# A change to a kernel

A Trainium2 kernel in Tile. Each change is traced through the code before it is run; then its result is given, and at the end why.

## The inputs

From the reference program:

~~~python
D_MODEL = 1024
BATCH = 1
SEQ = 256
DEPTH = 1
MEM_LEN = 256
MIX_WIDTH = 768
N_BRANCHES = 3
RNN_BLOCKS = 8
RNN_BLOCK = MIX_WIDTH // RNN_BLOCKS
RNN_CONV = 4
LRU_C = 8.0
GLA_HEADS = 4
GLA_DK = MIX_WIDTH // 2 // GLA_HEADS
GLA_DV = MIX_WIDTH // GLA_HEADS
GLA_LOW_RANK = 16
GLA_NORMALIZER = 16.0
GLA_CHUNK = 64
MEM_HEADS = 4
MEM_HEAD_DIM = MIX_WIDTH // MEM_HEADS
D_FF = 3 * D_MODEL
FFN_CONV = 3
EPS = 1e-6
IN_SPLITS = (MIX_WIDTH, GLA_HEADS * GLA_DK, GLA_HEADS * GLA_DK, GLA_HEADS * GLA_DV,
             GLA_HEADS * GLA_DV, GLA_LOW_RANK, MEM_HEADS * MEM_HEAD_DIM, N_BRANCHES * D_MODEL)
N_IN = sum(IN_SPLITS)
ATTN_HEADS = 6
ATTN_HEAD_DIM = 64
ATTN_WIDTH = ATTN_HEADS * ATTN_HEAD_DIM
MOBA_BLOCK = 256
MOBA_TOPK = 3
MOBA_QUERY_CHUNK = 64
SSD_HEADS = 6
SSD_HEAD_DIM = 64
SSD_WIDTH = SSD_HEADS * SSD_HEAD_DIM
SSD_GROUPS = 2
SSD_STATE = 128
SSD_CONV = 4
SSD_CHUNK = 128
XBC_WIDTH = SSD_WIDTH + 2 * SSD_GROUPS * SSD_STATE
POOL_WINDOWS = (2, 4, 8, 16)
def setup_inputs(seed=0):
    out = dict(first_inputs(seed))
    for name, value in second_inputs(seed + 1).items():
        if name != "x":
            out[name + "_2"] = value
    return out
def setup_inputs(seed=0):
    import zlib
    import numpy as np
    out = dict(_drawn_inputs(seed))
    spreads = {}
    factors = {'norm_mix': 2.878,
     'rg_b_a': 64.0,
     'rg_b_x': 64.0,
     'gla_b_decay': 8.0,
     'gla_norm': 6.715,
     'mem_norm': 8.0,
     'norm_ffn': 8.668,
     'ffn_conv_b': 26.43,
     'conv_b_2': 3.969,
     'rnn_conv_b': 8.0}
    for name, (base, spread) in spreads.items():
        noise = np.random.default_rng([zlib.crc32(name.encode()), seed]).standard_normal(out[name].shape)
        drawn = base * np.exp(spread * noise) if base else spread * noise
        out[name] = __import__('jax').numpy.asarray(drawn.astype(out[name].dtype))
    for name, factor in factors.items():
        out[name] = (out[name] * factor).astype(out[name].dtype)
    return out
~~~

## The kernel

This version passes the check below. Parts that the changes do not touch are left out, as marked.

~~~python
from contextlib import ExitStack
import numpy as np
import concourse.bass as bass
import concourse.tile as tile
from concourse import mybir
from concourse._compat import with_exitstack
F32 = mybir.dt.float32
F32R = mybir.dt.float32r
U32 = mybir.dt.uint32
I32 = mybir.dt.int32
AF = mybir.ActivationFunctionType
ALU = mybir.AluOpType
AX = mybir.AxisListType
P = 128
D = 1024
S = 256
KT = D // P
MIX = 768
MT = MIX // P
DK = 96
DV = 192
NH = 4
DFF = 3072
NF = DFF // P
FF2 = 2816
NF2 = FF2 // P
EPS = 1e-6
PAR_COLS = [
# ... lines 29 to 36 left out
POFF = {}
# ... lines 38 to 41 left out
NPAR = _o
CST_COLS = [("ident", 128), ("tri", 128), ("gmask", 128)]
COFF = {}
# ... lines 45 to 48 left out
NCST = _o
NCST2 = 128 + 512 + 256
RG_PAIRS = [(g * 3 + a, g * 3 + b) for g in range(2)
            for a, b in ((0, 0), (1, 0), (0, 1), (1, 1), (2, 1), (1, 2), (2, 2))]
BR_ORDER = (2, 0, 1)
IN2_ORDER = ("xbc3", "qk2_0", "xbc0", "qk2_1", "xbc1", "qk2_2", "vz0", "xbc2", "vz1", "pool", "vz2")
LAG = 3
def ffn_plan(up, dn, nf):
    plan = []
    for m in range(nf):
        plan.append((f"{up}{m}", KT, 256))
        if m % 2 == 1 and m // 2 >= LAG - 1:
            plan.append((f"{dn}{m // 2 - LAG + 1}", 2, 1024))
    return plan + [(f"{dn}{c}", 2, 1024) for c in range(nf // 2 - LAG + 1, nf // 2)]
# ... lines 63 to 85 left out
WOFF, WTOT = wplan()
# ... lines 87 to 89 left out
def build(ctx: ExitStack, tc: tile.TileContext, ins: dict, out: bass.AP, taps=None):
    nc = tc.nc
    act, dve, pool, pe = nc.scalar, nc.vector, nc.gpsimd, nc.tensor
    W = ins["w"]
    wrp = ctx.enter_context(tc.tile_pool(name="wrp", bufs=3))
    whp = ctx.enter_context(tc.tile_pool(name="whp", bufs=5))
    wlp = ctx.enter_context(tc.tile_pool(name="wlp", bufs=5))
    cp = ctx.enter_context(tc.tile_pool(name="cp", bufs=1))
    sp = ctx.enter_context(tc.tile_pool(name="sp", bufs=1))
    tp = ctx.enter_context(tc.tile_pool(name="tp", bufs=6))
    sm = ctx.enter_context(tc.tile_pool(name="sm", bufs=1))
    psp = ctx.enter_context(tc.tile_pool(name="psp", bufs=4, space=bass.MemoryType.PSUM))
    aup = ctx.enter_context(tc.tile_pool(name="aup", bufs=4, space=bass.MemoryType.PSUM))
    cnt = [0]
    def uid(p):
        cnt[0] += 1
        return f"{p}_{cnt[0]}"
    def t2(shape=None, dt=F32):
        return tp.tile(shape or [P, 512], dt, tag="t2", name=uid("t2"))
    def slot(tag, shape, dt=F32):
        return sp.tile(shape, dt, tag=tag, name=uid(tag))
    def small(shape):
        n = uid("sm")
        return sm.tile(shape, F32, tag=n, name=n)
    def bank(shape=None):
        return psp.tile(shape or [P, 2, 256], F32, tag="ps", name=uid("ps"))
    def aux(shape=None):
        return aup.tile(shape or [P, 2, 256], F32, tag="aux", name=uid("aux"))
    def tap(name, ap):
        if taps is not None and name in taps:
            nc.gpsimd.dma_start(taps[name], ap)
    def split(dst_h, dst_l, src, scale=None):
        if scale is None:
            act.activation(dst_h, src, AF.Copy)
            dve.tensor_tensor(dst_l, src, dst_h.bitcast(F32), op=ALU.subtract)
        else:
            act.activation(dst_h, src, AF.Identity, scale=scale)
            dve.scalar_tensor_tensor(dst_l, src, scale, dst_h.bitcast(F32),
                                     op0=ALU.mult, op1=ALU.subtract)
# ... lines 129 to 132 left out
    AHEAD = 3
    def emit_half(parts=1, between=None):
# ... lines 135 to 139 left out
        if i == 0:
            raws[name] = wrp.tile([P, 2048], F32, tag="raw", name=uid("raw"))
            if parts == 1:
                nc.sync.dma_start(raws[name][:, :n], src)
        raw = raws[name]
        wh = whp.tile([P, 1024], F32R, tag="wh", name=uid("wh"))
        wl = wlp.tile([P, 1024], F32R, tag="wl", name=uid("wl"))
# ... lines 147 to 157 left out
    def load_w(name, i):
        q = halves.index((name, i))
        while nxt[0] < min(q + AHEAD + 1, len(halves)):
            emit_half()
        return loaded.pop((name, i))
    def mm3(o, lh, ll, rh, rl, start, stop, skip=False):
        pe.matmul(o, lh, rh, start=start, stop=False, skip_group_check=skip)
        pe.matmul(o, lh, rl, start=False, stop=False, skip_group_check=skip)
        pe.matmul(o, ll, rh, start=False, stop=stop, skip_group_check=skip)
    def chunk_T(name, x, nk=KT, nm=2):
        ps = bank()
        for i in range(2):
            wh, wl = load_w(name, i)
            for m in range(nm):
                c = slice(m * P, (m + 1) * P)
                for k in range(nk // 2):
                    kk = i * (nk // 2) + k
                    mm3(ps[:, m, :], wh[:, k, c], wl[:, k, c], x[0][:, kk, :], x[1][:, kk, :],
                        kk == 0 and m == 0, kk == nk - 1, skip=True)
        return ps
    def chunk_tok(name, x, nk=KT):
        ps = bank()
        for i in range(2):
            wh, wl = load_w(name, i)
            for t in range(2):
                c = slice(t * P, (t + 1) * P)
                for k in range(nk // 2):
                    kk = i * (nk // 2) + k
                    mm3(ps[:, t, :], x[0][:, kk, c], x[1][:, kk, c], wh[:, k, :], wl[:, k, :],
                        kk == 0 and t == 0, kk == nk - 1, skip=True)
        return ps
    ones = cp.tile([P, P], F32, name="ones")
    dve.memset(ones, 1.0)
    par = cp.tile([P, NPAR], F32, name="par")
    nc.scalar.dma_start(par[:, :16], ins["par"][:, :16])
    warm = cp.tile([P, 1], F32, name="warm")
    act.activation(warm, ones[:, 0:1], AF.Identity)
    wps = aup.tile([P, P], F32, tag="aux", name="wps")
    for _ in range(12):
        pe.matmul(wps, ones, ones, start=True, stop=True)
    memr = slot("R1", [P, KT, S])
    xT = slot("R0", [P, KT, S])
    cst = cp.tile([P, NCST], F32, name="cst")
    def pv(name, i=0, n=1, rows=P):
        o, c = POFF[name]
        return par[:rows, o + i:o + i + n]
    def cv(name):
        o, c = COFF[name]
        return cst[:, o:o + c]
    ident, tri = cv("ident"), cv("tri")
    class Ssq:
        def __init__(self, scales=None):
            self.acc = None
            self.scales = scales
        def add(self, pair, src):
            sq = t2()
            if self.scales is None:
                act.activation(sq, src, AF.Square)
            else:
                for i in range(2):
                    act.activation(sq[:, i * 256:(i + 1) * 256], src[:, i * 256:(i + 1) * 256],
                                   AF.Square, scale=self.scales(2 * pair + i))
            if self.acc is None:
                self.acc = sq
            else:
                pool.tensor_tensor(self.acc, self.acc, sq, op=ALU.add)
            if pair == 3:
                pool.tensor_tensor(self.acc[:, :256], self.acc[:, :256], self.acc[:, 256:], op=ALU.add)
        def total(self):
            ps = aux([P, 2])
            for t in range(2):
                pe.matmul(ps[:, t:t + 1], self.acc[:, t * P:(t + 1) * P], ones[:, 0:1],
                          start=True, stop=True)
            return ps
    def wide(tag, rows=P):
        return sm.tile([rows, 256], F32, tag=tag, name=uid(tag))
    def mean_eps(src, n, dst=None):
        v = dst if dst is not None else small(src.shape)
        dve.tensor_scalar(v, src, 1.0 / n, EPS, op0=ALU.mult, op1=ALU.add)
        return v
    def rsqrt(v):
        y, h, t = small(v.shape), small(v.shape), small(v.shape)
        dve.tensor_scalar(y.bitcast(I32), v.bitcast(I32), -0.5, 1597463007.0, op0=ALU.mult, op1=ALU.add)
        dve.tensor_tensor(h, y, y, op=ALU.mult)
        dve.tensor_tensor(h, h, v, op=ALU.mult)
        dve.tensor_scalar(h, h, -0.5, 1.5, op0=ALU.mult, op1=ALU.add)
        dve.tensor_tensor(y, y, h, op=ALU.mult)
        dve.tensor_tensor(h, y, y, op=ALU.mult)
        dve.tensor_tensor(h, h, v, op=ALU.mult)
        dve.tensor_scalar(t, h, 0.375, -1.25, op0=ALU.mult, op1=ALU.add)
        dve.tensor_tensor(t, t, h, op=ALU.mult)
        dve.scalar_tensor_tensor(y, t, 1.875, y, op0=ALU.add, op1=ALU.mult)
        return y
    def widen(r, tag):
        ps = aux([P, 256])
        for t in range(2):
            pe.matmul(ps[:, t * P:(t + 1) * P], r[:, t:t + 1].to_broadcast([P, P]), ident,
                      start=True, stop=True)
        w = wide(tag)
        act.activation(w, ps, AF.Copy)
        return w
    def bc2(bc):
        return bc[:, None, :].to_broadcast([P, 2, 256])
    def flat(ap):
        return ap.rearrange("p a b -> p (a b)")
# ... lines 263 to 265 left out
    def mem_part(i):
        nc.sync.dma_start(memr[:, 2 * i:2 * i + 2, :], ins["memT"][:, 2 * i:2 * i + 2, :])
        for k in (2 * i, 2 * i + 1):
            split(mh[:, k, :], ml[:, k, :], memr[:, k, :], pv("g_mem", k))
    emit_half(2, mem_part)
    emit_half(2, mem_part)
    emit_half(2)
    emit_half(2)
    nc.sync.dma_start(cst, ins["cst"])
    emit_half()
    for i in range(2):
        nc.sync.dma_start(xT[:, 4 * i:4 * i + 4, :], ins["xT"][:, 4 * i:4 * i + 4, :])
    nc.sync.dma_start(par[:, 16:], ins["par"][:, 16:])
    c0 = chunk_T("memk0", m)
    sm_ = Ssq()
    for i in range(4):
        sm_.add(i, flat(memr[:, 2 * i:2 * i + 2, :]))
    c1 = chunk_T("memk1", m)
    rm_tok = rsqrt(mean_eps(sm_.total(), D))
    xh = slot("H0", [P, KT, S], F32R)
    xl = slot("H1", [P, KT, S], F32R)
    h = (xh, xl)
    sx = Ssq()
    for i in range(4):
        for k in (2 * i, 2 * i + 1):
            split(xh[:, k, :], xl[:, k, :], xT[:, k, :], pv("g_mix", k))
        sx.add(i, flat(xT[:, 2 * i:2 * i + 2, :]))
    c2 = chunk_T("memk2", m)
    rm = widen(rm_tok, "nA")
    lanes = [[], []]
    def step(n=1):
        for _ in range(n):
            for ln in lanes:
                while ln:
                    try:
                        next(ln[0])
                        break
                    except StopIteration:
                        ln.pop(0)
    def drain_bg():
        while any(lanes):
            step()
    mk = slot("M0", [P, MT, S])
    mv = slot("M2", [P, 2, MIX])
    mq = slot("M1", [P, MT, S])
    def evac_T(dst, ps, bc):
        dve.tensor_tensor(dst, ps, bc2(bc), op=ALU.mult)
    def evac_tok(dst, j, ps, rt, func=AF.Identity):
        for t in range(2):
            act.activation(dst[:, t, j * 256:(j + 1) * 256], ps[:, t, :], func, scale=rt[:, t:t + 1])
    for j, ps in enumerate((c0, c1, c2)):
# ... lines 317 to 326 left out
    def log1p_exp_neg_abs(dst, x, shape):
# ... lines 328 to 331 left out
        act.activation(e, e, AF.Exp, scale=-1.0)
# ... lines 333 to 337 left out
        for c in (15, 13, 11, 9, 7, 5, 3):
            dve.scalar_tensor_tensor(dst, dst, 1.0 / c, s2, op0=ALU.add, op1=ALU.mult)
        dve.scalar_tensor_tensor(dst, dst, 1.0, s, op0=ALU.add, op1=ALU.mult)
        dve.tensor_scalar(dst, dst, 2.0, None, op0=ALU.mult)
    log1p_exp_neg_abs(c8, lam, [P, 6])
    dve.scalar_tensor_tensor(c8, lam, 0.0, c8, op0=ALU.min, op1=ALU.subtract)
    dve.tensor_scalar(nc8, c8, -8.0, None, op0=ALU.mult)
    dve.tensor_scalar(c8, c8, 8.0, None, op0=ALU.mult)
    def pieces(hd):
        return (((0, 0, 128), (1, 0, 64)), ((1, 64, 128), (2, 0, 128)),
                ((3, 0, 128), (4, 0, 64)), ((4, 64, 128), (5, 0, 128)))[hd]
    outc = [None, None]
    def mem_attention():
        sc = DV ** -0.5
        prs = (slot("GQ", [P, 2, 2, 256]), slot("GK", [P, 2, 2, 256]))
        yield
        for hd in range(NH):
            pr = prs[hd // 2][:, hd % 2]
            ps = aux()
            for q in range(2):
                for i, (f, r0, r1) in enumerate(pieces(hd)):
                    pe.matmul(ps[:, q, :], mq[r0:r1, f, q * P:(q + 1) * P], mk[r0:r1, f, :],
                              start=i == 0, stop=i == 1)
            mx = small([P, 2])
            dve.tensor_reduce(mx, ps, axis=AX.X, op=ALU.max)
            dve.tensor_scalar(mx, mx, -sc, None, op0=ALU.mult)
            su = small([P, 2])
            for q in range(2):
                act.activation(pr[:, q, :], ps[:, q, :], AF.Exp, scale=sc, bias=mx[:, q:q + 1],
                               accum_out=su[:, q:q + 1])
            dve.reciprocal(su, su)
            for q in range(2):
                dve.tensor_scalar(pr[:, q, :], pr[:, q, :], su[:, q:q + 1], None, op0=ALU.mult)
            if hd % 2 == 1:
                yield
        yield
        och = slot("M0", [P, MT, S], F32R)
        ocl = slot("M1", [P, MT, S], F32R)
        outc[0], outc[1] = och, ocl
        pts = []
        for hd in range(NH):
            pr = prs[hd // 2][:, hd % 2]
            pt = aux()
            for mt in range(2):
                for q in range(2):
                    pe.transpose(pt[:, mt, q * P:(q + 1) * P], pr[:, q, mt * P:(mt + 1) * P], ident)
            pts.append(t2([P, 2, 256]))
            act.activation(pts[-1], pt, AF.Copy)
        yield
        pvb = None
        for hd in range(NH):
            d0 = 0
            for f, r0, r1 in pieces(hd):
                if r0 == 0 and f % 2 == 0:
                    pvb = aux()
                ps = pvb[:, f % 2, :]
                for mt in range(2):
                    pe.matmul(ps[r0:r1, :], mv[:, mt, hd * DV + d0:hd * DV + d0 + r1 - r0],
                              pts[hd][:, mt, :], start=mt == 0, stop=mt == 1)
                d0 += r1 - r0
                if r1 == P and f % 2 == 1:
                    split(och[:, f - 1:f + 1, :], ocl[:, f - 1:f + 1, :], pvb)
        yield
    for j in range(3):
        ps = chunk_T(f"mq{j}", h)
        evac_T(mq[:, 2 * j:2 * j + 2, :], ps, rx)
    tap("mk", mk)
    tap("mv", mv)
    tap("mq", mq)
    lanes[0].append(mem_attention())
    zr = slot("S0", [P, MT, S])
    xr = slot("S1", [P, MT, S])
    xrh = slot("S2", [P, MT, S], F32R)
    xrl = slot("S3", [P, MT, S], F32R)
    def conv_tile(dst, src, w, b, width):
        act.activation(dst, src, AF.Identity, scale=w(width - 1), bias=b)
        for s in range(1, width):
            dve.scalar_tensor_tensor(dst[:, s:], src[:, :S - s], w(width - 1 - s), dst[:, s:],
                                     op0=ALU.mult, op1=ALU.add)
    for j in range(3):
        ps = chunk_T(f"zrnn{j}", h)
        evac_T(zr[:, 2 * j:2 * j + 2, :], ps, rx)
        for f in (2 * j, 2 * j + 1):
            conv_tile(xr[:, f, :], zr[:, f, :], lambda i: pv("rnn_w", 6 * i + f), pv("rnn_b", f), 4)
            split(xrh[:, f, :], xrl[:, f, :], xr[:, f, :])
        step()
    tap("xr", xr)
    outa = [None, None]
    rgt = {}
    def rg_gate(name, bias, tag):
        r = slot(tag, [P, MT, S])
        for g in range(2):
            wh, wl = load_w(name, g)
            ps = None
            for mi in range(3):
                mm = 3 * g + mi
                if mm % 2 == 0 or mi == 0:
                    ps = bank()
                idx = [i for i, (k, m_) in enumerate(RG_PAIRS) if m_ == mm]
                for n, i in enumerate(idx):
                    k = RG_PAIRS[i][0]
                    mm3(ps[:, mm % 2, :], wh[:, i - 7 * g, :], wl[:, i - 7 * g, :], xrh[:, k, :],
                        xrl[:, k, :], n == 0, n == len(idx) - 1)
                act.activation(r[:, mm, :], ps[:, mm % 2, :], AF.Sigmoid, bias=pv(bias, mm))
        return r
    def rg_chain():
        r, ig = rgt["r"], rgt["i"]
        a = slot("S2", [P, MT, S])
        th = slot("S3", [P, MT, S])
        for f in range(MT):
            act.activation(a[:, f, :], r[:, f, :], AF.Exp, scale=c8[:, f:f + 1])
            act.activation(th[:, f, :], r[:, f, :], AF.Tanh, scale=nc8[:, f:f + 1])
        dve.tensor_tensor(flat(ig), flat(ig), flat(xr), op=ALU.mult)
        yield
        sq = slot("S4", [P, MT, S])
        act.activation(flat(sq), flat(a), AF.Square)
        dve.scalar_tensor_tensor(flat(th), flat(sq), 1.0, flat(th), op0=ALU.add, op1=ALU.mult)
        pool.memset(a[:, :, 0:1], 0.0)
        act.activation(flat(th), flat(th), AF.Sqrt)
        yield
        dve.tensor_tensor(flat(ig), flat(ig), flat(th), op=ALU.mult)
        hh = slot("S1", [P, MT, S])
        dve.tensor_tensor_scan(flat(hh), flat(a), flat(ig), 0.0, op0=ALU.mult, op1=ALU.add)
        yield
        tap("h", hh)
        oah = slot("S2", [P, MT, S], F32R)
        oal = slot("S4", [P, MT, S], F32R)
        outa[0], outa[1] = oah, oal
        split(flat(oah), flat(oal), flat(hh))
        yield
    gq = slot("GQ", [DK, NH, S])
    gk = slot("GK", [DK, NH, S])
    gst = {}
    def head_dma(dst, src, f0):
        pass
    for j in range(3):
        ps = chunk_T(f"qk{j}", h)
        st = t2([P, 2, 256])
        evac_T(st, ps, rx)
        for mi in range(2):
            ft = 2 * j + mi
            dst = gq if ft < 3 else gk
            r = (ft % 3) * P
            end = r + P
            src0 = 0
            while r < end:
                hd, p0 = divmod(r, DK)
                n = min(DK - p0, end - r)
                nc.gpsimd.dma_start(dst[p0:p0 + n, hd, :], st[src0:src0 + n, mi, :])
                r += n
                src0 += n
        step(1)
    rgt["r"] = rg_gate("rga", "rg_ba", "S4")
    step()
    rgt["i"] = rg_gate("rgx", "rg_bx", "S0")
    step()
    lanes[1].append(rg_chain())
    zd = wide("nD", 16)
    ps = chunk_T("dec", h, nm=1)
    dve.tensor_tensor(zd, ps[:16, 0, :], rx[:16], op=ALU.mult)
    gv = slot("V0", [P, 2, MIX])
    gg = slot("V1", [P, 2, MIX])
    gl = {}
    def gla_gates():
        gA = slot("H2", [DK, 2, 1024])
        gB = slot("H3", [DK, 2, 1024])
        gl["A"], gl["B"] = gA, gB
        d, e = gA[:, 0, :], gA[:, 1, :]
        mn, msk = gB[:, 0, :], gB[:, 1, :]
        pool.memset(msk, 1.0)
        pool.memset(msk.rearrange("p (c i) -> p c i", i=64)[:, :, 0:1], 0.0)
        gdw = slot("S5", [16, 384])
        nc.gpsimd.dma_start(gdw, ins["gdw"])
        for hp in range(2):
            ps = aux()
            for i in range(2):
                hd = 2 * hp + i
                pe.matmul(ps[:DK, i, :], gdw[:, hd * DK:(hd + 1) * DK], zd, start=True, stop=True)
                act.activation(d[:, hd * 256:(hd + 1) * 256], ps[:DK, i, :], AF.Identity,
                               bias=pv("gla_b", hd, rows=DK))
        act.activation(e, d, AF.Abs)
        act.activation(e, e, AF.Exp, scale=-1.0)
        act.activation(e, e, AF.Ln, bias=ones[:DK, 0:1])
        dve.scalar_tensor_tensor(mn, d, 0.0, e, op0=ALU.min, op1=ALU.subtract)
        yield
        G = d
        dve.tensor_tensor_scan(G, msk, mn, 0.0, op0=ALU.mult, op1=ALU.add)
        yield
        eg = e
        act.activation(eg, G, AF.Exp, scale=1.0 / 16)
        q2, k2 = flat(gq), flat(gk)
        dve.scalar_tensor_tensor(q2, eg, DK ** -0.5, q2, op0=ALU.mult, op1=ALU.mult)
        ke = mn
        act.activation(ke, G, AF.Exp, scale=-1.0 / 16)
        dve.tensor_tensor(ke, ke, k2, op=ALU.mult)
        yield
        G3 = G.rearrange("p (c i) -> p c i", i=64)
        glast = G3[:, :, 63:64]
        df = msk
        dve.tensor_tensor(df.rearrange("p (c i) -> p c i", i=64), glast.to_broadcast([DK, 16, 64]),
                          G3, op=ALU.subtract)
        act.activation(df, df, AF.Exp, scale=1.0 / 16)
        dec = small([DK, 16])
        act.activation(dec, G3[:, :, 63], AF.Exp, scale=1.0 / 16)
        dve.tensor_tensor(k2, k2, df, op=ALU.mult)
        gl["dec"] = dec
        gl["ke"] = ke.rearrange("p (h t) -> p h t", h=NH)
        yield
    def gla_scores():
        smt = slot("S3", [P, 2, NH, P])
        kt = slot("S1", [P, 2, NH * DK])
        gl["smt"], gl["kt"] = smt, kt
        ke = gl["ke"]
        pool.memset(smt, 0.0)
        gm = cv("gmask").bitcast(U32)[:, None, :].to_broadcast([P, NH, P])
        for t in range(2):
            ps = aux([P, NH, P])
            for hd in range(NH):
                pe.matmul(ps[:, hd, :], ke[:, hd, t * P:(t + 1) * P], gq[:, hd, t * P:(t + 1) * P],
                          start=True, stop=True)
            dve.copy_predicated(smt[:, t, :, :], gm, ps)
            rows = P if t == 0 else 64
            ps = aux([P, NH * DK])
            for hd in range(NH):
                pe.transpose(ps[:rows, hd * DK:(hd + 1) * DK], gk[:, hd, t * P:t * P + rows],
                             ident[:DK, :DK])
            act.activation(kt[:rows, t, :], ps[:rows, :], AF.Copy)
        yield
    def gla_state():
        kt, dec = gl["kt"], gl["dec"]
        sta = slot("S0", [DK, 2, MIX])
        stc = slot("S5", [DK, MIX])
        sts = [sta[:, 0, :], sta[:, 1, :], stc]
        gl["sts"] = sts
        for n in range(3):
            r = slice(64 * (n % 2), 64 * (n % 2) + 64)
            for hp in range(2):
                ps = aux([P, 2, DV])
                for i in range(2):
                    hd = 2 * hp + i
                    pe.matmul(ps[:DK, i, :], kt[r, n // 2, hd * DK:(hd + 1) * DK],
                              gv[r, n // 2, hd * DV:(hd + 1) * DV], start=True, stop=True)
                if n == 0:
                    act.activation(sts[0][:, hp * 384:(hp + 1) * 384],
                                   ps[:DK].rearrange("p a b -> p (a b)"), AF.Copy)
                else:
                    for i in range(2):
                        hd = 2 * hp + i
                        c = slice(hd * DV, (hd + 1) * DV)
                        dve.scalar_tensor_tensor(sts[n][:, c], sts[n - 1][:, c],
                                                 dec[:, hd * 4 + n:hd * 4 + n + 1],
                                                 ps[:DK, i, :], op0=ALU.mult, op1=ALU.add)
            yield
    outb = [None, None]
    def gla_out():
        smt, sts = gl["smt"], gl["sts"]
        ob = slot("M2", [P, 2, MIX])
        for t in range(2):
            ssq = small([P, NH])
            pss = []
            for hp in range(2):
                ps = aux([P, 2, DV])
                pss.append(ps)
                for i in range(2):
                    hd = 2 * hp + i
                    c = slice(hd * DV, (hd + 1) * DV)
                    pe.matmul(ps[:, i, :], smt[:, t, hd, :], gv[:, t, c], start=True, stop=False,
                              skip_group_check=True)
                    for n in (2 * t, 2 * t + 1):
                        if n == 0:
                            continue
                        r = slice(64 * (n % 2), 64 * (n % 2) + 64)
                        pe.matmul(ps[r, i, :], gq[:, hd, n * 64:(n + 1) * 64], sts[n - 1][:, c],
                                  start=False, stop=True, skip_group_check=True)
                for i in range(2):
                    hd = 2 * hp + i
                    jk = t2()
                    act.activation(jk[:, :DV], ps[:, i, :], AF.Square, accum_out=ssq[:, hd:hd + 1])
            rs = rsqrt(mean_eps(ssq, DV))
            for hd in range(NH):
                c = slice(hd * DV, (hd + 1) * DV)
                dve.scalar_tensor_tensor(ob[:, t, c], pss[hd // 2][:, hd % 2, :],
                                         rs[:, hd:hd + 1], gg[:, t, c],
                                         op0=ALU.mult, op1=ALU.mult)
            yield
        yield
        obh = slot("V0", [P, MT, S], F32R)
        obl = slot("S1", [P, MT, S], F32R)
        outb[0], outb[1] = obh, obl
        for j in range(3):
            ps = aux()
            for mi in range(2):
                for t in range(2):
                    pe.transpose(ps[:, mi, t * P:(t + 1) * P],
                                 ob[:, t, (2 * j + mi) * P:(2 * j + mi + 1) * P], ident)
            for mi in range(2):
                f = 2 * j + mi
                split(obh[:, f, :], obl[:, f, :], ps[:, mi, :], pv("gla_n", f))
        yield
    for j in range(3):
        evac_tok(gv, j, chunk_tok(f"v{j}", h), rx_tok)
        if j == 0:
            lanes[0].append(gla_gates())
        step()
    for j in range(3):
        evac_tok(gg, j, chunk_tok(f"g{j}", h), rx_tok, AF.Silu)
        step()
    lanes[0].append(gla_scores())
    lanes[0].append(gla_state())
    lanes[0].append(gla_out())
    merged = slot("R1", [P, KT, S])
    gh = None
    for bi, b in enumerate(BR_ORDER):
        if bi == 2:
            drain_bg()
            gh = slot("H2", [P, KT, S], F32R)
            glo = slot("H3", [P, KT, S], F32R)
        for j in range(4):
            ps = chunk_T(f"gate{b}_{j}", h)
            sg = t2([P, 2, 256])
            dve.tensor_tensor(sg, ps, bc2(rx), op=ALU.mult)
            act.activation(sg, sg, AF.Sigmoid)
            o = (outa, outb, outc)[b]
            ps = chunk_T(f"br{b}_{j}", o, nk=MT)
            dst = merged[:, 2 * j:2 * j + 2, :]
            if bi == 0:
                dve.tensor_tensor(dst, ps, sg, op=ALU.mult)
            else:
                dve.tensor_tensor(sg, ps, sg, op=ALU.mult)
                (dve if bi == 2 else pool).tensor_tensor(dst, dst, sg, op=ALU.add)
            if bi == 2:
                split(gh[:, 2 * j:2 * j + 2, :], glo[:, 2 * j:2 * j + 2, :], dst)
            else:
                step()
    tap("merged", merged)
    x1 = slot("R1", [P, KT, S])
    x1h = slot("H0", [P, KT, S], F32R)
    x1l = slot("H1", [P, KT, S], F32R)
    s1 = Ssq()
    def new_x(dst, ps, res, j, dh, dl, gain, ssqs):
        c = slice(2 * j, 2 * j + 2)
        dve.tensor_tensor(dst[:, c, :], ps, res[:, c, :], op=ALU.add)
        for k in (2 * j, 2 * j + 1):
            split(dh[:, k, :], dl[:, k, :], dst[:, k, :], gain(k))
        for s in ssqs:
            s.add(j, flat(dst[:, c, :]))
    for j in range(4):
        new_x(x1, chunk_T(f"wout{j}", (gh, glo)), xT, j, x1h, x1l, lambda k: pv("g_ffn", k), [s1])
    tap("x1", x1)
    def down_T(name, ph, accs, first, last):
        w = [load_w(name, 0)]
        if last:
            w.append(load_w(name, 1))
            od = [(m, k) for m in range(8) for k in range(2)]
        else:
            od = [(m, k) for k in range(2) for m in range(8)]
        for mo, k in od:
            if k == len(w):
                w.append(load_w(name, 1))
            wh, wl = w[k]
            c = slice(mo * P, (mo + 1) * P)
            mm3(accs[mo // 2][:, mo % 2, :], wh[:, 0, c], wl[:, 0, c], ph[0][:, k, :], ph[1][:, k, :],
                first and mo % 2 == 0 and k == 0, last and k == 1, skip=True)
    fin_g2 = small([P, 8])
    dve.tensor_tensor(fin_g2, pv("g_fin", 0, 8), pv("g_mix2", 0, 8), op=ALU.mult)
    def ffn(names, nf, x, ssq, rtag, body, down, mk_accs):
        pend, wait, st = [], [], {"accs": None, "hl": None, "r": None}
        def finish(m_, ps):
            if m_ % 2 == 0:
                st["hl"] = slot(f"S{(m_ // 2) % 4}", [P, 2, 2, 256], F32R)
            body(m_, ps, st["r"], st["hl"])
            if m_ % 2 == 1:
                pend.append((m_ // 2, st["hl"]))
        def run_down():
            c, t = pend.pop(0)
            if st["accs"] is None:
                st["accs"] = mk_accs()
            down(f"{names[1]}{c}", (t[:, 0], t[:, 1]), st["accs"], c == 0, c == nf // 2 - 1)
        rt = None
        for m_ in range(nf):
            wait.append((m_, chunk_T(f"{names[0]}{m_}", x)))
            if m_ == 0:
                continue
            if m_ == 1:
                rt = rsqrt(mean_eps(ssq.total(), D))
                continue
            if m_ == 2:
                st["r"] = widen(rt, rtag)
            while wait:
                finish(*wait.pop(0))
            if len(pend) == LAG:
                run_down()
        while pend:
            run_down()
        return st["accs"]
    def split_hl(hl, i, src):
        split(hl[:, 0, i, :], hl[:, 1, i, :], src)
    def ffn1_body(m_, ps, r, hl):
        u = t2([P, 2, 256])
        y = t2([P, 2, 256])
        dve.tensor_tensor(u, ps, bc2(r), op=ALU.mult)
        for i in range(2):
            f = m_ + NF * i
            conv_tile(y[:, i, :], u[:, i, :], lambda q: pv("ffn_w", 48 * q + f), pv("ffn_b", f), 3)
        act.activation(y[:, 0, :], y[:, 0, :], AF.Gelu_apprx_tanh)
        dve.tensor_tensor(y[:, 0, :], y[:, 0, :], y[:, 1, :], op=ALU.mult)
        split_hl(hl, m_ % 2, y[:, 0, :])
    accs = ffn(("up", "dn"), NF, (x1h, x1l), s1, "nA", ffn1_body, down_T,
               lambda: [aux() for _ in range(4)])
    x2 = slot("R0", [P, KT, S])
    x2h = slot("H2", [P, KT, S], F32R)
# ... lines 749 to 768 left out
    at = {}
    sd = {}
    def attention():
# ... lines 772 to 776 left out
        for hd in range(6):
# ... lines 778 to 791 left out
        for hd in range(6):
            act.activation(p0[:, hd, :], p0[:, hd, :], AF.Exp, bias=mx[:, hd:hd + 1],
                           accum_out=su[:, hd:hd + 1])
            act.activation(p1[:, hd, :], p1[:, hd, :], AF.Exp, bias=mx[:, 6 + hd:7 + hd],
                           accum_out=su[:, 6 + hd:7 + hd])
        dve.reciprocal(su, su)
        for hd in range(6):
            eng = pool if hd % 2 else dve
            eng.tensor_scalar(p0[:, hd, :], p0[:, hd, :], su[:, hd:hd + 1], None, op0=ALU.mult)
            eng.tensor_scalar(p1[:, hd, :], p1[:, hd, :], su[:, 6 + hd:7 + hd], None, op0=ALU.mult)
        yield
        yield
        pa = slot("M0", [P, 4, 384])
        pb = slot("R0", [P, 2, 384])
        pts = [pa[:, i, :] for i in range(4)] + [pb[:, i, :] for i in range(2)]
        for hd in range(6):
            pt = aux([P, 384])
            pe.transpose(pt[:, 0:128], p0[:, hd, :], ident)
            pe.transpose(pt[:, 128:256], p1[:, hd, 0:128], ident)
            pe.transpose(pt[:, 256:384], p1[:, hd, 128:256], ident)
            act.activation(pts[hd], pt, AF.Copy)
        yield
        v = at["v"]
        for hp in range(3):
            ps = aux([P, 256])
            for kt in range(2):
                for i in range(2):
                    hd = 2 * hp + i
                    r = slice(64 * i, 64 * i + 64)
                    c = slice(64 * hd, 64 * hd + 64)
                    if kt == 0:
                        pe.matmul(ps[r, :], v[:, 0, c], pts[hd][:, 0:256], start=True, stop=False,
                                  skip_group_check=True)
                    else:
                        pe.matmul(ps[r, 128:256], v[:, 1, c], pts[hd][:, 256:384], start=False,
                                  stop=True, skip_group_check=True)
            split(mxh[:, hp, :], mxl[:, hp, :], ps)
        yield
    def v6(ap):
        return ap.rearrange("p (a b) -> p a b", a=6)
    def bc6(ap):
        return ap.unsqueeze(2).to_broadcast([P, 6, 64])
    def ssd_dt():
        ps = aux([P, 2, 6])
        for t in range(2):
            pe.transpose(ps[:, t, :], dtT[:, t * P:(t + 1) * P], ident[:6, :6])
        x = small([P, 2, 6])
        dve.tensor_tensor(x, ps, pv("dtb", 0, 6)[:, None, :].to_broadcast([P, 2, 6]), op=ALU.add)
        log1p_exp_neg_abs(dt_tok, x, [P, 2, 6])
        dve.scalar_tensor_tensor(dt_tok, x, 0.0, dt_tok, op0=ALU.max, op1=ALU.add)
        a = small([P, 6])
        act.activation(a, pv("alog", 0, 6), AF.Exp)
        dta = small([P, 2, 6])
        dve.scalar_tensor_tensor(dta, dt_tok, -1.0, a[:, None, :].to_broadcast([P, 2, 6]),
                                 op0=ALU.mult, op1=ALU.mult)
        yield
        yield
        ps = aux([P, 2, 6])
        for t in range(2):
            pe.matmul(ps[:, t, :], tri, dta[:, t, :], start=True, stop=True)
        acum = small([P, 2, 6])
        dve.tensor_copy(acum, ps)
        L = slot("M2", [P, 2, 6, P])
        dtl = small([P, 6])
        for t in range(2):
            for hh in range(2):
                ps = aux([P, 3, P])
                for i in range(3):
                    hd = 3 * hh + i
                    pe.matmul(ps[:, i, :], dta[:, t, hd:hd + 1].to_broadcast([P, P]), tri,
                              start=True, stop=True)
                for i in range(3):
                    hd = 3 * hh + i
                    act.activation(L[:, t, hd, :], ps[:, i, :], AF.Relu, scale=-1.0,
                                   bias=acum[:, t, hd:hd + 1])
                if t == 0:
                    dve.tensor_tensor(dtl[:, 3 * hh:3 * hh + 3], ps[:, :, P - 1],
                                      acum[:, 0, 3 * hh:3 * hh + 3], op=ALU.subtract)
        lf = L.rearrange("p a b c -> p (a b c)")
        act.activation(lf, lf, AF.Exp, scale=-1.0)
        act.activation(dtl, dtl, AF.Exp)
        eac = small([P, 6])
        act.activation(eac, acum[:, 1, :], AF.Exp)
        sd["L"], sd["dte"], sd["eac"] = L, dtl, eac
        yield
    def ssd_main():
        L = sd["L"]
        xdt = slot("S5", [P, 2, 384])
        xsd = slot("S0", [P, 2, 384])
        gm = t2([P, 4, P])
        ps = aux([P, 4, P])
        for t in range(2):
            for g in range(2):
                c = slice(t * P, (t + 1) * P)
                pe.matmul(ps[:, 2 * t + g, :], bcc[:, g, c], bcc[:, 2 + g, c], start=True, stop=True)
        dve.tensor_tensor(gm, ps, tri[:, None, :].to_broadcast([P, 4, P]), op=ALU.mult)
        for t in range(2):
            ps = aux([P, 384])
            for f in range(3):
                pe.transpose(ps[:, f * P:(f + 1) * P], xsc[:, f, t * P:(t + 1) * P], ident)
            dve.tensor_tensor(v6(xdt[:, t, :]), v6(ps), bc6(dt_tok[:, t, :]), op=ALU.mult)
            dve.tensor_tensor(v6(xsd[:, t, :]), v6(ps), bc6(pv("dskip", 0, 6)), op=ALU.mult)
        ps = aux([P, 256])
        for g in range(2):
            pe.transpose(ps[:, g * P:(g + 1) * P], bcc[:, g, 0:P], ident)
        bt = t2()
        act.activation(bt[:, :256], ps, AF.Copy)
        for t in range(2):
            for g in range(2):
# ... lines 901 to 906 left out
        ps = aux([P, 2, DV])
# ... lines 908 to 920 left out
        ps = aux([P, 2, DV])
# ... lines 922 to 929 left out
        ssq = small([P, 4])
# ... lines 931 to 948 left out
    def xbc_conv(f):
        src = xs[:, f, :] if f < 3 else bcx[:, f - 3, :]
        dst = xsc[:, f, :] if f < 3 else bcc[:, f - 3, :]
        conv_tile(dst, src, lambda i: pv("cw2", 7 * i + f), pv("cb2", f), 4)
        act.activation(dst, dst, AF.Silu)
# ... lines 954 to 991 left out
    def pool_mix():
# ... lines 993 to 998 left out
        def dbl(dst, src, w):
            act.activation(dst[..., 0:w], src[..., 0:w], AF.Copy)
            dve.tensor_tensor(dst[..., w:], src[..., w:], src[..., :S - w], op=ALU.add)
# ... lines 1002 to 1005 left out
        for r, f, w_ in ((slice(0, 64), 0, s2[:, 0, :]), (slice(64, 128), 0, s4[:, 0, :]),
                         (slice(0, 64), 1, s8), (slice(64, 128), 1, s16)):
            dve.tensor_tensor(dv[r, f, :], w_[r], pcnt[r, f, :], op=ALU.mult)
        dve.tensor_tensor(dv, dv, pp, op=ALU.subtract)
    def pool_out():
        pw = c2[:, 640:896]
        for f in range(2):
            ps = aux([P, 256])
            pe.matmul(ps, pw[:, f * P:(f + 1) * P], at["dv"][:, f, :], start=True, stop=True)
            split(mxh[:, 3 + f, :], mxl[:, 3 + f, :], ps, pv("pscale", f))
    wait2 = []
    for i, name in enumerate(IN2_ORDER):
        ps = (chunk_tok if name.startswith("vz") else chunk_T)(name, h2)
        wait2.append((name, ps))
        if i == 1:
            v1 = mean_eps(sa.total(), D)
            v2 = small([P, 2])
            dve.tensor_scalar(v2, sb.total(), 1.0 / D, None, op0=ALU.mult)
            dve.scalar_tensor_tensor(v2, v1, EPS, v2, op0=ALU.mult, op1=ALU.add)
            e2_tok = rsqrt(v2)
        if i == 2:
            e2 = widen(e2_tok, "nC")
            r2_tok = rsqrt(v1)
        if i >= 2:
            while wait2:
                evac2(*wait2.pop(0), e2)
            if name == "vz2":
                pool_out()
            step()
        if name == "qk2_1":
            lanes[1].append(ssd_dt())
        elif name == "xbc1":
            lanes[0].append(attention())
        elif name == "xbc2":
            lanes[1].append(ssd_main())
        elif name == "qk2_2":
            r2 = widen(r2_tok, "nB")
        elif name == "vz0":
            for k in range(KT):
                dve.scalar_tensor_tensor(yT[:, k, :], x2[:, k, :], pv("g_fin", k), r2,
                                         op0=ALU.mult, op1=ALU.mult)
        elif name == "pool":
            pool_mix()
    tap("xsc", xsc)
    tap("bcc", bcc)
    tap("y", yT)
    x3 = slot("R0", [P, KT, S])
    x3h = slot("H2", [P, KT, S], F32R)
    x3l = slot("H3", [P, KT, S], F32R)
    accs = [bank() for _ in range(4)]
    for i in range(4):
        down_T(f"wo2_{i}", (mxh[:, 2 * i:2 * i + 2, :], mxl[:, 2 * i:2 * i + 2, :]), accs,
               i == 0, i == 3)
        if i > 0:
            step()
    drain_bg()
    s3 = Ssq()
    for j in range(4):
        new_x(x3, accs[j], yT, j, x3h, x3l, lambda k: pv("g_ffn2", k), [s3])
    tap("x3", x3)
    nfb = slot("GQ", [P, D])
    nc.gpsimd.dma_start(nfb, ins["nf"])
    def accs_tok():
        accs = [aux([P, 512]) for _ in range(4)]
        for t in range(2):
            for n in range(2):
                for i in range(4):
                    k = 4 * n + i
                    pe.matmul(accs[2 * t + n][:, i * P:(i + 1) * P], x3[:, k, t * P:(t + 1) * P], ident,
                              start=i == 0, stop=False, skip_group_check=True)
        return accs
    def down_tok(name, ph, accs, first, last):
        w = [load_w(name, 0)]
        if last:
            w.append(load_w(name, 1))
            od = [(t, n, k) for t in range(2) for n in range(2) for k in range(2)]
        else:
            od = [(t, n, k) for k in range(2) for t in range(2) for n in range(2)]
        for t, n, k in od:
            if k == len(w):
                w.append(load_w(name, 1))
            wh, wl = w[k]
            c = slice(t * P, (t + 1) * P)
            q = slice(n * 512, (n + 1) * 512)
            mm3(accs[2 * t + n], ph[0][:, k, c], ph[1][:, k, c], wh[:, 0, q], wl[:, 0, q],
                False, last and k == 1, skip=True)
    def ffn2_body(m_, ps, r, hl):
        u = t2([P, 2, 256])
        dve.tensor_tensor(u, ps, bc2(r), op=ALU.mult)
        act.activation(u[:, 0, :], u[:, 0, :], AF.Silu)
        dve.tensor_tensor(u[:, 0, :], u[:, 0, :], u[:, 1, :], op=ALU.mult)
        split_hl(hl, m_ % 2, u[:, 0, :])
    accs = ffn(("gu", "dn2_"), NF2, (x3h, x3l), s3, "nA", ffn2_body, down_tok, accs_tok)
    for t in range(2):
        ssq = small([P, 2])
        for n in range(2):
            jk = t2()
            act.activation(jk, accs[2 * t + n], AF.Square, accum_out=ssq[:, n:n + 1])
        r = small([P, 1])
        dve.tensor_tensor(r, ssq[:, 0:1], ssq[:, 1:2], op=ALU.add)
        r = rsqrt(mean_eps(r, D))
        for n in range(2):
            o = t2()
            dve.scalar_tensor_tensor(o, accs[2 * t + n], r, nfb[:, n * 512:(n + 1) * 512],
                                     op0=ALU.mult, op1=ALU.mult)
            nc.sync.dma_start(out[t * P:(t + 1) * P, n * 512:(n + 1) * 512], o)
def tcol(v):
    v = np.asarray(v, np.float32).reshape(-1)
    return np.ascontiguousarray(v.reshape(-1, P).T)
def tcols(w):
    w = np.asarray(w, np.float32)
    return np.concatenate([tcol(r) for r in w], axis=1)
def kchunks(w, n):
    w = np.asarray(w, np.float32)
    k = w.shape[0] // P
    w3 = w.reshape(k, P, -1).transpose(1, 0, 2)
    return [w3[:, :, j * n:(j + 1) * n] for j in range(w3.shape[2] // n)]
def pack(inp):
    g = {k: np.asarray(v) for k, v in inp.items()}
    for k in list(g):
        if k not in ("x", "mem", "final_norm", "norm_final_2"):
            g[k] = g[k][0]
    f32 = np.float32
    w_in = g["w_in"]
# ... lines 1130 to 1132 left out
    def put(name, arrs):
        for j, a in enumerate(arrs):
            ch[f"{name}{j}"] = a
# ... lines 1136 to 1206 left out
    def tT(a):
        return np.ascontiguousarray(np.asarray(a, f32)[0].reshape(S, KT, P).transpose(2, 1, 0))
# ... lines 1209 to 1214 left out
def kernel(**inputs):
    import concourse.bacc as bacc
    from concourse.bass_utils import run_bass_kernel_spmd
    arrays = pack(inputs)
    nc = bacc.Bacc("TRN2", target_bir_lowering=False, num_devices=1)
    ins = {k: nc.dram_tensor(k, v.shape, F32, kind="ExternalInput").ap() for k, v in arrays.items()}
    out = nc.dram_tensor("out_0_dram", (S, D), F32, kind="ExternalOutput").ap()
    with tile.TileContext(nc) as tc:
        build(tc, ins, out)
    r = run_bass_kernel_spmd(nc, [arrays], core_ids=[0])
    return r.results[0]["out_0_dram"].reshape(1, S, D)
~~~

## The check

Each version is built for the chip and then run in the instruction-level simulator with its race detector on. The run must end, and the outputs must be finite and agree with the reference within bounds. A version can fail by a data race, a semaphore race, a deadlock, NaN or inf, wrong values, a read of memory that it has not written, or a refusal by the build. The simulator fills memory that was never written with NaN and refuses most reads of bytes that still belong to an earlier tile. Tile gives a tile its slot at its first write; tiles of one tag take their slots in the order in which the code first writes them, while other ready work may be reordered; a deadlock over slots is found when the kernel is built.

## Change 1, to the kernel above

~~~diff
--- before.py
+++ after.py
@@ -239,9 +239,8 @@
         y, h, t = small(v.shape), small(v.shape), small(v.shape)
         dve.tensor_scalar(y.bitcast(I32), v.bitcast(I32), -0.5, 1597463007.0, op0=ALU.mult, op1=ALU.add)
         dve.tensor_tensor(h, y, y, op=ALU.mult)
-        dve.tensor_tensor(h, h, v, op=ALU.mult)
-        dve.tensor_scalar(h, h, -0.5, 1.5, op0=ALU.mult, op1=ALU.add)
-        dve.tensor_tensor(y, y, h, op=ALU.mult)
+        dve.scalar_tensor_tensor(h, h, -0.5, v, op0=ALU.mult, op1=ALU.mult)
+        dve.scalar_tensor_tensor(y, h, 1.5, y, op0=ALU.add, op1=ALU.mult)
         dve.tensor_tensor(h, y, y, op=ALU.mult)
         dve.tensor_tensor(h, h, v, op=ALU.mult)
         dve.tensor_scalar(t, h, 0.375, -1.25, op0=ALU.mult, op1=ALU.add)
@@ -384,19 +383,19 @@
             pts.append(t2([P, 2, 256]))
             act.activation(pts[-1], pt, AF.Copy)
         yield
-        pvb = None
-        for hd in range(NH):
-            d0 = 0
-            for f, r0, r1 in pieces(hd):
-                if r0 == 0 and f % 2 == 0:
-                    pvb = aux()
-                ps = pvb[:, f % 2, :]
+        for hp in range(2):
+            f0 = 3 * hp
+            h0, h1 = 2 * hp, 2 * hp + 1
+            for f, parts in ((f0, ((h0, 0, 0, 128),)),
+                             (f0 + 1, ((h0, 128, 0, 64), (h1, 0, 64, 128))),
+                             (f0 + 2, ((h1, 64, 0, 128),))):
+                ps = aux([P, 256])
                 for mt in range(2):
-                    pe.matmul(ps[r0:r1, :], mv[:, mt, hd * DV + d0:hd * DV + d0 + r1 - r0],
-                              pts[hd][:, mt, :], start=mt == 0, stop=mt == 1)
-                d0 += r1 - r0
-                if r1 == P and f % 2 == 1:
-                    split(och[:, f - 1:f + 1, :], ocl[:, f - 1:f + 1, :], pvb)
+                    for hd, d0, r0, r1 in parts:
+                        pe.matmul(ps[r0:r1, :], mv[:, mt, hd * DV + d0:hd * DV + d0 + r1 - r0],
+                                  pts[hd][:, mt, :], start=mt == 0, stop=mt == 1,
+                                  skip_group_check=True)
+                split(och[:, f, :], ocl[:, f, :], ps)
         yield
     for j in range(3):
         ps = chunk_T(f"mq{j}", h)
@@ -448,13 +447,11 @@
             act.activation(a[:, f, :], r[:, f, :], AF.Exp, scale=c8[:, f:f + 1])
             act.activation(th[:, f, :], r[:, f, :], AF.Tanh, scale=nc8[:, f:f + 1])
         dve.tensor_tensor(flat(ig), flat(ig), flat(xr), op=ALU.mult)
-        yield
         sq = slot("S4", [P, MT, S])
         act.activation(flat(sq), flat(a), AF.Square)
         dve.scalar_tensor_tensor(flat(th), flat(sq), 1.0, flat(th), op0=ALU.add, op1=ALU.mult)
         pool.memset(a[:, :, 0:1], 0.0)
         act.activation(flat(th), flat(th), AF.Sqrt)
-        yield
         dve.tensor_tensor(flat(ig), flat(ig), flat(th), op=ALU.mult)
         hh = slot("S1", [P, MT, S])
         dve.tensor_tensor_scan(flat(hh), flat(a), flat(ig), 0.0, op0=ALU.mult, op1=ALU.add)
@@ -491,7 +488,6 @@
     step()
     rgt["i"] = rg_gate("rgx", "rg_bx", "S0")
     step()
-    lanes[1].append(rg_chain())
     zd = wide("nD", 16)
     ps = chunk_T("dec", h, nm=1)
     dve.tensor_tensor(zd, ps[:16, 0, :], rx[:16], op=ALU.mult)
@@ -642,6 +638,8 @@
     for j in range(3):
         evac_tok(gg, j, chunk_tok(f"g{j}", h), rx_tok, AF.Silu)
         step()
+    for _ in rg_chain():
+        pass
     lanes[0].append(gla_scores())
     lanes[0].append(gla_state())
     lanes[0].append(gla_out())
@@ -684,7 +682,7 @@
     for j in range(4):
         new_x(x1, chunk_T(f"wout{j}", (gh, glo)), xT, j, x1h, x1l, lambda k: pv("g_ffn", k), [s1])
     tap("x1", x1)
-    def down_T(name, ph, accs, first, last):
+    def down_T(name, ph, accs, first, last, mid=None):
         w = [load_w(name, 0)]
         if last:
             w.append(load_w(name, 1))
@@ -693,6 +691,8 @@
             od = [(m, k) for k in range(2) for m in range(8)]
         for mo, k in od:
             if k == len(w):
+                if mid is not None:
+                    mid()
                 w.append(load_w(name, 1))
             wh, wl = w[k]
             c = slice(mo * P, (mo + 1) * P)
@@ -844,6 +844,7 @@
         dta = small([P, 2, 6])
         dve.scalar_tensor_tensor(dta, dt_tok, -1.0, a[:, None, :].to_broadcast([P, 2, 6]),
                                  op0=ALU.mult, op1=ALU.mult)
+        yield
         yield
         yield
         ps = aux([P, 2, 6])
@@ -1055,10 +1056,7 @@
     accs = [bank() for _ in range(4)]
     for i in range(4):
         down_T(f"wo2_{i}", (mxh[:, 2 * i:2 * i + 2, :], mxl[:, 2 * i:2 * i + 2, :]), accs,
-               i == 0, i == 3)
-        if i > 0:
-            step()
-    drain_bg()
+               i == 0, i == 3, step if i == 2 else None)
     s3 = Ssq()
     for j in range(4):
         new_x(x3, accs[j], yT, j, x3h, x3l, lambda k: pv("g_ffn2", k), [s3])
@@ -1098,17 +1096,28 @@
     accs = ffn(("gu", "dn2_"), NF2, (x3h, x3l), s3, "nA", ffn2_body, down_tok, accs_tok)
     for t in range(2):
         ssq = small([P, 2])
+        o = [t2(), t2()]
         for n in range(2):
+            nf = nfb[:, n * 512:(n + 1) * 512]
             jk = t2()
             act.activation(jk, accs[2 * t + n], AF.Square, accum_out=ssq[:, n:n + 1])
-        r = small([P, 1])
-        dve.tensor_tensor(r, ssq[:, 0:1], ssq[:, 1:2], op=ALU.add)
-        r = rsqrt(mean_eps(r, D))
-        for n in range(2):
-            o = t2()
-            dve.scalar_tensor_tensor(o, accs[2 * t + n], r, nfb[:, n * 512:(n + 1) * 512],
+            if n == 0:
+                dve.tensor_tensor(o[0], accs[2 * t], nf, op=ALU.mult)
+        v, r, q = small([P, 1]), small([P, 1]), small([P, 1])
+        dve.tensor_scalar(v, ssq[:, 0:1], 1.0 / D, EPS, op0=ALU.mult, op1=ALU.add)
+        dve.scalar_tensor_tensor(v, ssq[:, 1:2], 1.0 / D, v, op0=ALU.mult, op1=ALU.add)
+        act.activation(r, v, AF.Sqrt)
+        dve.reciprocal(r, r)
+        dve.tensor_tensor(q, r, r, op=ALU.mult)
+        dve.scalar_tensor_tensor(q, q, -0.5, v, op0=ALU.mult, op1=ALU.mult)
+        dve.scalar_tensor_tensor(r, q, 1.5, r, op0=ALU.add, op1=ALU.mult)
+        act.activation(o[0], o[0], AF.Copy, scale=r)
+        nc.scalar.dma_start(out[t * P:(t + 1) * P, 0:512], o[0])
+        for i in range(2):
+            c = slice(256 * i, 256 * i + 256)
+            dve.scalar_tensor_tensor(o[1][:, c], accs[2 * t + 1][:, c], r, nfb[:, 512 + 256 * i:768 + 256 * i],
                                      op0=ALU.mult, op1=ALU.mult)
-            nc.sync.dma_start(out[t * P:(t + 1) * P, n * 512:(n + 1) * 512], o)
+            nc.sync.dma_start(out[t * P:(t + 1) * P, 512 + 256 * i:768 + 256 * i], o[1][:, c])
 def tcol(v):
     v = np.asarray(v, np.float32).reshape(-1)
     return np.ascontiguousarray(v.reshape(-1, P).T)
~~~

### Trace

1. The diff, hunk by hunk.
 - `rsqrt`: three vector operations become two, on the same `small` tiles `y`, `h`, `v`.
 - `mem_attention` PV: three two-bank-half tiles `pvb` become six `aux([P, 256])` tiles, one per feature tile `f`, with `mt` outermost and a split per `f`.
 - `rg_chain`: two yields go. Its lane entry goes, and it is run to its end after the `g` loop (tags S1 to S4).
 - `down_T`: gains `mid`, called before the second half is loaded.
 - `ssd_dt`: one more yield.
 - `wo2` loop: `step()` after i = 1, 2, 3 and `drain_bg()` go; one `step` is passed as `mid` at i = 2.
 - Final block: new normalisation, `o` built per half, stores on two queues, fewer `small` tiles.

2. `rsqrt`. Old: h = y²·v, then 1.5 − 0.5h, then y·h. New: `scalar_tensor_tensor(h, h, -0.5, v, mult, mult)` gives −0.5·y²·v, and `(h + 1.5) * y` follows. The value is the same up to rounding. All operands are SBUF tiles of one shape, written earlier in the function, and the in-place operands cover identical elements.

3. PV indices. For hp = 0: f = 0 takes head 0, d 0..128, rows 0:128. f = 1 takes head 0, d 128..192, rows 0:64, and head 1, d 0..64, rows 64:128. f = 2 takes head 1, d 64..192. `pieces` gives (0,0,128),(1,0,64) and (1,64,128),(2,0,128), with d0 running 0,128 and 0,64, so the two agree. For hp = 1, f = 3, 4, 5 and heads 2, 3 repeat this. All of `och[:, 0..5]` is written.

4. Does the interleaving at f = 1 lose a partial sum? The order is: head 0 rows 0:64 start, head 1 rows 64:128 start, then both with `start=False`. The Trainium skill's PSUM page says a starting matmul clears bits over the bank for only the 32-partition quadrants that it writes. Rows 0:64 are quadrants 0 and 1, and rows 64:128 are quadrants 2 and 3. The second start therefore leaves the first group's bits set. The two matmuls are different column tiles of a full 128-row contraction, not different row tiles. Both add correctly.

5. Six `aux` tiles over four slots: each is read by the two operations of its `split`, directly after its matmuls, and nothing later reads it. At most four `pts` tiles of tag `t2` are held, as before. No slot cycle follows.

6. `rg_chain` slots. S2: `xrh`, `a`, `oah`. S3: `xrl`, `th`, then `smt`. S4: `r`, `sq`, `oal`. S1: `xr`, `hh`, then `kt`. S0: `zr`, `ig`, then `sta`. Could a GLA tile be first written before the chain's tile on that tag? `for _ in rg_chain(): pass` precedes `lanes[0].append(gla_scores())`, and only `gla_scores` and `gla_state` write `smt`, `kt` and `sta`.

7. Lane 0 up to that point. `mem_attention` takes steps from `zrnn` (3), `qk` (3) and then `rga`, where it ends. `gla_gates` takes v0, v1, v2 and g0, and ends at g1. It writes H2, H3, S5 and GQ/GK contents, none of them a chain tag. The chain removes nothing from lane 0's progress, because `step` advances each lane separately.

8. Inside the chain, `r` is last read by `Tanh` before `sq` takes S4, and `xr` is last read by the `ig` product before `hh` takes S1. `pool.memset(a[:, :, 0:1])` still follows the Square in code and precedes the scan. `outa` is filled before branch 0, which is second in `BR_ORDER`. The yields carried no data.

9. `ssd_dt` count. It is appended after i = 3 (`qk2_1`). Nexts: i = 4 reaches the first yield, i = 5 the second, i = 6 the added one, i = 7 builds `L`, `dtl`, `eac` and yields. `ssd_main` is appended at the end of i = 7. At i = 8 `ssd_dt` raises StopIteration, is popped, and the `while ln` loop starts `ssd_main` in that step. In the old count `ssd_dt` ended at i = 7, with `ssd_main` also starting at i = 8. `sd["L"]` is set before use, and later counts are unchanged.

10. Removed steps and drain. `wo2_0` reads `mxh` 0, 1; `wo2_1` reads 2, 3; `wo2_2` reads 4, 5; `wo2_3` reads 6, 7. Attention writes 0..2 and `pool_out` writes 3 and 4 at `vz2`. `ssd_main` is left as writer of 5..7. In the old code no step preceded `wo2_1`, so attention had already ended in code order by `vz2`.

11. When does `ssd_main` write 5..7? Nexts come at i = 8, 9, 10, then the old fourth after `wo2_1`, the fifth after `wo2_2`. The new fourth is `mid` at `wo2_2`. There `od` runs all eight `k == 0` products on `mxh[:, 4]`, then at the first `k == 1` has `k == len(w)`, calls `mid()`, and only then reads `mxh[:, 5]`. Index 5 is reached by the same next as before.

12. Could indices 6 and 7 have depended on the old fifth next? The tail of `ssd_main` is left out, so its yields after `ssq` are not visible. The printed lines force only that 5 was written by the fourth next. A split across nexts would leave 6 and 7 unwritten at `wo2_3`; no printed line shows such a split.

13. Space around `mid`: the four `bank()` accumulators hold tag `ps`, while the visible `ssd_main` tiles use `aux`, which is separate. The step is emitted before `load_w(name, 1)` and takes no weight tile itself. The `mid` default keeps the `ffn` calls of `down_T` unchanged.

14. Final block, t = 0. Tag `t2` first writes run jk, o[0], jk, o[1]; t = 1 repeats, eight tiles over six slots. Each jk is released after its write, each o after its stores, so reuse closes. Square on the scalar engine and the product on the vector engine read the same bank of `accs[0]`; the framework's bank tracking orders two engines on one tensor's bank.

15. Arithmetic: v = ssq0/D + EPS + ssq1/D, r = 1/sqrt(v), q = −0.5·r²·v, r = (q + 1.5)·r, one Newton step. Both `ssq` columns are written before they are read. o[0] = accs·nf·r, and o[1] halves use columns 0:256 and 256:512 with `nfb` 512:768 and 768:1024. Stores cover 0:512, 512:768, 768:1024 exactly once.

16. `act.activation(o[0], o[0], AF.Copy, scale=r)`: is a per-partition scale legal with Copy? The Trainium skill's ScalarE pages give ACTIVATE scale and bias as immediates or [P,1] operands and mention special operand handling for Copy, without forbidding a scale. `r` is [P, 1] in SBUF. The scalar-queue store of `o[0]` is a plain copy ordered by the tile dependency. The new local `nf` is not a free name of any printed nested function.

17. Forecast: a pass is expected. The riskiest access is the read of `mxh` 5..7 after the drain is removed. For index 5 it is closed by `mid()` standing before `w.append(load_w(name, 1))`; for 6 and 7 it rests on an unprinted tail. The next risk is Copy with a tensor scale. No certain fault was found.

Verdict before the run: it passes the check (chance of passing: 80 in 100).

### Result

The version passed the check.

## Why change 1 passed

A near version deadlocked:

~~~text
DeadlockException: Deadlock detected!
Tile S3_266_2055 (needed by I-2057, InstActivation from kernel.py::448) is waiting for a slot of tag 'S3' of pool 'sp' (bufs=1); all of that tag's slots are held by S3_259_2027.
Tile S4_267_2069 (needed by I-2070, InstActivation from kernel.py::451) is waiting for a slot of tag 'S4' of pool 'sp' (bufs=1); all of that tag's slots are held by S4_174_1355.
Tile S0_282_2187 (needed by I-2192, InstActivation from kernel.py::577) is waiting for a slot of tag 'S0' of pool 'sp' (bufs=1); all of that tag's slots are held by S0_184_1418.
[cut]
~~~

From that version to this one:

~~~diff
--- before.py
+++ after.py
@@ -639,5 +639,6 @@
         evac_tok(gg, j, chunk_tok(f"g{j}", h), rx_tok, AF.Silu)
         step()
-    lanes[1].append(rg_chain())
+    for _ in rg_chain():
+        pass
     lanes[0].append(gla_scores())
     lanes[0].append(gla_state())
~~~

The likeliest break is the moved `rg_chain`, because it shares one-slot tags with the GLA generators: S3 for `th` then `smt`, S0 for `ig` then `sta`. Rule, from the stated Tile behaviour and the message: a tag with `bufs=1` serves tiles in the order of their first writes in the code, and a later tile waits for the earlier one's last access.

`for _ in rg_chain(): pass` stands before `lanes[0].append(gla_scores())`, so `th`, `sq`, `hh`, `oah` and `oal` are first written, and all chain reads emitted, before `smt`, `kt` or `sta`.

The near version differs only there: `lanes[1].append(rg_chain())`. `step` serves lane 0 first, so `gla_scores` wrote `smt` before the chain wrote `th`. That matches `S3_266_2055`, needed by an activation, waiting on `S3_259_2027`. The tile names fit this cycle: `th` waits for `smt`. `smt` is last read in `gla_out`, which needs `sta`. `sta` (`S0_282_2187`) waits for `ig` (`S0_184_1418`), and `ig`'s last reader, the scan, needs `th`. `S4_267_2069` is `sq` waiting for `r`, which the blocked `Tanh` still reads.

In the earlier kernel the chain entered lane 1 right after `rg_gate("rgx", ...)`, steps ahead of `gla_scores`.

The trace in hindsight. Step 6 decided it: it asked whether a GLA tile could be first written ahead of the chain's tile on a shared tag, and closed that with the loop standing before the `gla_scores` append. Step 7's count holds: six yields end `mem_attention` at the `rga` step, and four yields end `gla_gates` at g1.

Step 12 rested on left-out lines of `ssd_main`. The pass settles it: `mxh` 6 and 7 were ready before `wo2_3` without the old fifth step. Steps 10 and 11 also inferred the writers of `mxh` 5 to 7. Step 16's doubt about `AF.Copy` with a tensor scale is settled for the build and simulator; a chip run is not run.

To carry over. When a generator that shares one-slot tags is moved among interleaved lanes, list the first writes per tag in the order `step` emits them, and check that no later user's tile comes first while its release depends on the generator still waiting.
